# A change to a kernel

A Trainium2 kernel in Tile. Each change is traced through the code before it is run; then its result is given, and at the end why.

## The inputs

From the reference program:

~~~python
D_MODEL = 2048
BATCH = 1
SEQ = 256
DEPTH = 1
DEC_BATCH = 8
DEC_SEQ = 4
PAST_LEN = 1024
PAGE_SIZE = 128
D_FF = 5632
RMS_EPS = 1e-6
RW_HEADS = 16
RW_HEAD_DIM = 64
RW_DIM = RW_HEADS * RW_HEAD_DIM
RW_LORA_W = 64
RW_LORA_A = 64
RW_LORA_G = 128
RW_PROJ = 3 * RW_DIM + RW_LORA_W + RW_LORA_A + RW_LORA_G
RW_LN_EPS = 64e-5
NSA_HEADS = 8
NSA_KV_HEADS = 2
NSA_HPG = NSA_HEADS // NSA_KV_HEADS
NSA_HEAD_DIM = 128
NSA_DIM = NSA_HEADS * NSA_HEAD_DIM
NSA_KV_DIM = NSA_KV_HEADS * NSA_HEAD_DIM
CMP_BLOCK = 32
CMP_HID = 256
SEL_BLOCK = 64
TOP_N = 16
WINDOW = 512
N_BUCKETS = 32
REL_MAX_EXACT = 16
REL_MAX_DIST = 1024
Q_BLOCK = 128
NEG_BIG = -1e30
FORCE_BONUS = 1e4
IN_COLS = RW_PROJ + NSA_DIM + 6 * NSA_KV_DIM + 3 * NSA_HEADS + 2 * D_MODEL
kernel_name = "rwkv7_nsa_parallel_macaron_step"
~~~

The reference program's inputs, by name, type and shape:

~~~text
x_prompt: float32 [1, 256, 2048]
x_sample: float32 [8, 4, 2048]
cache_kv: float32 [1, 80, 128, 4, 2, 128]
cache_win: float32 [1, 8, 512, 2, 2, 128]
state_rwkv: float32 [1, 8, 16, 64, 64]
state_shift: float32 [1, 8, 3328]
page_table: int32 [8, 8]
ffn1_pre_g: float32 [1, 2048]
ffn1_post_g: float32 [1, 2048]
ffn1_w1: float32 [1, 2048, 5632]
ffn1_w3: float32 [1, 2048, 5632]
ffn1_w2: float32 [1, 5632, 2048]
mix_pre_g: float32 [1, 2048]
mix_post_g: float32 [1, 2048]
w_in: float32 [1, 2048, 10008]
rw_mu: float32 [1, 3328]
rw_w0: float32 [1, 1024]
rw_w2: float32 [1, 64, 1024]
rw_a0: float32 [1, 1024]
rw_a2: float32 [1, 64, 1024]
rw_g2: float32 [1, 128, 1024]
rw_k_k: float32 [1, 1024]
rw_k_a: float32 [1, 1024]
rw_r_k: float32 [1, 16, 64]
rw_lnx_w: float32 [1, 1024]
rw_lnx_b: float32 [1, 1024]
cmp_pe: float32 [1, 32, 2, 128]
cmp_w1: float32 [1, 2, 4096, 256]
cmp_w2: float32 [1, 2, 256, 128]
w_br_rw: float32 [1, 1024, 2048]
w_br_nsa: float32 [1, 1024, 2048]
w_out: float32 [1, 2048, 2048]
ffn2_pre_g: float32 [1, 2048]
ffn2_post_g: float32 [1, 2048]
ffn2_w1: float32 [1, 2048, 5632]
ffn2_w3: float32 [1, 2048, 5632]
ffn2_w2: float32 [1, 5632, 2048]
rel_bias: float32 [32, 8]
~~~

## The kernel

This version passes the check below. Parts that the changes do not touch are left out, as marked.

~~~python
from contextlib import ExitStack
import numpy as np
import concourse.bass as bass
import concourse.tile as tile
from concourse import mybir
F32 = mybir.dt.float32
F32R = mybir.dt.float32r
I32 = mybir.dt.int32
AF = mybir.ActivationFunctionType
OP = mybir.AluOpType
AX = mybir.AxisListType
PSUM = bass.MemoryType.PSUM
DRAM = bass.MemoryType.DRAM
D = 2048
KT = 16
NP = 256
NS = 32
NT = NP + NS
NB = 8
FF_PARTS = (16, 16, 12)
DECAY_SCALE = 0.5 * float(np.exp(-0.5))
NEG = -1e30
EPS = 1e-6
LN_EPS = 64e-5
QSCALE = 128 ** -0.5
CH = 9
VEC = {}
# ... lines 28 to 32 left out
NVEC = _c
BUCKET_LO = list(range(16)) + [16, 21, 27, 35, 46, 59, 77, 99, 128, 166, 216, 280, 363, 470, 609, 790]
class Ctx:
    pass
def setup(tc, ctx, a):
    nc = tc.nc
    K = Ctx()
    K.tc, K.nc, K.a, K.ctx = tc, nc, a, ctx
    K.queue, K.rate, K.credit = [], 1.0, 0.0
    K.ticks, K.hold = 0, 0
    K.gang = Gang(K)
    K.ahead = lambda: tc.high_priority(offset=4000)
    K.cst = ctx.enter_context(tc.tile_pool(name="cst", bufs=1))
    K.ps = ctx.enter_context(tc.tile_pool(name="ps", bufs=1, space=PSUM))
    K.xnp = ctx.enter_context(tc.tile_pool(name="xnp", bufs=1))
    K.st = ctx.enter_context(tc.tile_pool(name="st", bufs=1))
    K.vec = K.cst.tile([128, NVEC], F32, name="vec")
    nc.sync.dma_start(K.vec, a["vec"])
    K.cg = K.cst.tile([128, CG_W], F32, name="cg")
    K.ident = K.cg[:, 0:128]
    K.mean = K.cg[:, 128:256]
    K.eps = K.cst.tile([128, 2], F32, name="eps")
    nc.vector.memset(K.eps[:, 0:1], EPS)
    nc.vector.memset(K.eps[:, 1:2], LN_EPS)
    K.xhi = K.xnp.tile([128, KT, NT], F32R, name="xhi")
    K.xlo = K.xnp.tile([128, KT, NT], F32R, name="xlo")
    return K
CG_W = 256
def granule(K, src, w=256, n=4):
    nc = K.nc
    raw = K.st.tile([128, 4, 256], F32, name="raw", bufs=3)[:, :n, :w]
    K.last_dma = nc.sync.dma_start(raw, src)
    for q in range(0, n, 2):
        r = raw[:, q:q + 2]
        hi = K.st.tile([128, 2, 256], F32R, name="whi", bufs=4)[:, :, :w]
        nc.scalar.copy(hi, r)
        lo = K.st.tile([128, 2, 256], F32R, name="wlo", bufs=4)[:, :, :w]
        nc.vector.tensor_sub(lo, r, hi.bitcast(F32))
        for k in range(2):
            yield q + k, hi[:, k], lo[:, k]
# ... lines 73 to 86 left out
def force(K):
    r = step(K)
    if r is None:
        K.ticks = K.hold
    return r is not False
def order(K, ins, first):
    K.tc.add_manual_dep(ins, first.name, mybir.DependencyInfo(mybir.DependencyClass.NoSync, mybir.DependencyReason.DATA),
                        reason="order")
class Gang:
    def __init__(self, K):
        self.K, self.on = K, False
        self.block, self.pos = None, 0
        self.ins, self.wrote, self.readers = [], {}, {}
        self.slots, self.dense, self.inside = {}, None, False
    @staticmethod
    def spans(x):
        ap = getattr(x, "bass_ap", None)
        if ap is None:
            return None
        steps = [(int(s), int(n)) for s, n in ap.ap]
        width, rows = int(np.prod(ap.tensor.shape[1:])), steps[0][1]
        base = int(ap.offset)
        part, off = base // width, base % width
        cols = np.array([off])
        for s, n in steps[1:]:
            cols = (cols[:, None] + s * np.arange(n)[None]).ravel()
        return ap.tensor.name, width, slice(part // 32, (part + rows + 31) // 32), cols
    def local(self, x):
        ap = getattr(x, "bass_ap", None)
        return ap is not None and getattr(ap.tensor, "_space", DRAM) != DRAM
# ... lines 117 to 155 left out
    def close(self):
# ... lines 157 to 162 left out
        for at, need in found:
# ... lines 164 to 169 left out
            for v in sorted(need - have):
                self.K.tc.add_manual_dep(self.ins[first][0], self.ins[v][0].name,
# ... lines 172 to 174 left out
def follow(K, ins, first):
    K.tc.add_manual_dep(ins.ins, first.ins.name,
                        mybir.DependencyInfo(mybir.DependencyClass.NoSync, mybir.DependencyReason.DATA), reason="order")
def tick(K):
    K.ticks += 1
    K.credit = min(K.credit + K.rate, max(K.rate, 2.0))
    while K.credit >= 1:
        K.credit -= 1
        if not step(K):
            K.credit = 0.0
def drain(K, left=0):
    while len(K.queue) > left and force(K):
        pass
def chain(*gens):
    for g in gens:
        yield from g
# ... lines 191 to 207 left out
def dense_multi(K, specs, xhi, xlo, nm=2, before=None):
    nc = K.nc
    w = 128 * nm
    accs = [[K.ps.tile([128, 512], F32, name="acc", bufs=4)[:, :NT] for _ in range(nm)] for _ in specs]
    n = len(specs[0])
    for gi in range(n):
# ... lines 214 to 227 left out
def dense(K, grans, xhi, xlo, nm=2):
    return dense_multi(K, [grans], xhi, xlo, nm)[0]
def split_scaled(K, x, hi, lo, g):
    nc = K.nc
    a = nc.scalar.activation(hi, x, AF.Copy, scale=g)
    nc.vector.scalar_tensor_tensor(lo, x, g, hi.bitcast(F32), op0=OP.mult, op1=OP.subtract)
    return a
def split(K, x, hi, lo):
    nc = K.nc
    nc.scalar.copy(hi, x)
    nc.vector.tensor_sub(lo, x, hi.bitcast(F32))
class SumSq:
    def __init__(self, K, pool):
        self.K, self.pool = K, pool
        self.acc, self.last = None, []
    def add(self, x, last=False):
        nc = self.K.nc
        if self.acc is None:
            self.acc = self.pool.tile([128, NT], F32, name="ssacc", bufs=2)
            return nc.scalar.square(self.acc, x)
        sq = self.pool.tile([128, NT], F32, name="sq", bufs=3)
        ins = nc.scalar.square(sq, x)
        if last:
            self.last.append(sq)
        else:
            nc.gpsimd.tensor_tensor(self.acc, self.acc, sq, op=OP.add)
        return ins
    def rstd(self, out, copy=True):
        K = self.K
# ... lines 257 to 259 left out
        for i, t in enumerate(parts):
            for q in range(4):
                nc.tensor.matmul(p[32 * q:32 * q + 32], K.mean[:, 0:32], t[:, 72 * q:72 * q + 72], start=i == 0,
                                 stop=i == len(parts) - 1, tile_position=(0, 32 * q))
        s = self.pool.tile([128, 72], F32, name="std", bufs=1)
        nc.scalar.activation(s, p, AF.Sqrt, bias=K.eps[:, 0:1])
        nc.vector.reciprocal(s, s)
        r = pst(K, "pv")[:, :NT]
        for q in range(4):
            nc.tensor.matmul(r[:, 72 * q:72 * q + 72], K.ident[:, 32 * q:32 * q + 1].to_broadcast([128, 128]), s,
                             start=True, stop=True)
# ... lines 271 to 273 left out
def sqrt_table(K, ss):
    d = ss.pool.tile([128, 1], F32, name="sqrt0", bufs=1)
    K.nc.scalar.activation(d, ss.acc[:, 0:1], AF.Sqrt)
def enter(K, x, pre, pool, rstd, load=None, upd=None):
    ss = SumSq(K, pool)
    g = K.vec[:, VEC[pre]]
    for gi in range(4):
        if load is not None:
            for kt in (4 * gi, 4 * gi + 2):
                K.nc.sync.dma_start(x[:, kt:kt + 2], load[:, kt:kt + 2])
            if gi == 2:
                K.nc.sync.dma_start(K.cg, K.a["cg"])
        for kt in range(4 * gi, 4 * gi + 4):
            if upd is not None:
                upd(kt)
            last = split_scaled(K, x[:, kt], K.xhi[:, kt], K.xlo[:, kt], g[:, kt:kt + 1])
            if kt < 8:
                done = last
        if gi == 3:
            for kt in range(KT):
                sq = ss.add(x[:, kt], kt >= KT - 2)
                if load is not None:
                    follow(K, sq, done)
            ss.rstd(rstd)
        yield
def post_norm(K, x, u, ss, pool):
    nc = K.nc
    rp = pool.tile([128, NT], F32, name="rpost", bufs=1)
    rps = ss.rstd(rp, copy=False)
    def mul(eng, s, r):
        return eng.tensor_tensor(u[:, s], u[:, s], r[:, None, :].to_broadcast([128, s.stop - s.start, NT]), op=OP.mult)
    def add(eng, s):
        return eng.tensor_tensor(x[:, s], x[:, s], u[:, s], op=OP.add)
    return mul, add, rp, rps
def updater(K, x, u, ss, pool):
    nc = K.nc
    mul, add, rp, rps = post_norm(K, x, u, ss, pool)
    last = []
    def upd(kt):
        if kt < 4:
            m = mul(nc.vector, slice(kt, kt + 1), rp if kt else rps)
            if kt:
                follow(K, m, last[-1])
            else:
                nc.scalar.copy(rp, rps)
            last.append(add(nc.vector, slice(kt, kt + 1)))
        elif kt % 2 == 0:
            s = slice(kt, kt + 2)
            mul(nc.gpsimd, s, rp)
            add(nc.vector, s)
# ... lines 324 to 328 left out
    def pair(eng, s, r, queue):
        m = mul(eng, s, r)
        if eng in last:
            follow(K, m, last[eng])
        elif r is rps:
            nc.scalar.copy(rp, rps)
        last[eng] = add(eng, s)
        queue.dma_start(y[:, s], x[:, s])
# ... lines 337 to 342 left out
def first_pair(K, w1, b1, w3, b3, before):
    return dense_multi(K, [[w1[b1, g] for g in range(4)], [w3[b3, g] for g in range(4)]], K.xhi, K.xlo, before=before)
def ffn(K, first, w1, w3, w2, post, pool, rstd):
    tc, nc = K.tc, K.nc
    f = pool.tile([128, KT, NT], F32, name="f")
    hhi = pool.tile([128, 16, NT], F32R, name="hhi")
    hlo = pool.tile([128, 16, NT], F32R, name="hlo")
    gh = pool.tile([128, KT], F32, name="gh", bufs=1)
    nc.scalar.mul(gh, K.vec[:, VEC[post]], 0.5)
    ss = SumSq(K, pool)
    def up(a1, blk):
        us = []
        for m in range(2):
            t = pool.tile([128, NT], F32, name="ut", bufs=3)
            nc.vector.tensor_tensor(t, a1[m], rstd, op=OP.mult)
            nc.scalar.activation(t, t, AF.Silu)
            nc.gpsimd.tensor_tensor(t, t, rstd, op=OP.mult)
            us.append(t)
        return us
    t0 = 0
    for part, nt in enumerate(FF_PARTS):
        for b in range(nt // 2):
# ... lines 365 to 373 left out
            for m in range(2):
                h = pool.tile([128, NT], F32, name="uh", bufs=2)
# ... lines 376 to 394 left out
CR_W = 616
def cr_const():
# ... lines 397 to 403 left out
    for i, w in ((0, np.ones((32, 32), np.float32)), (1, seq)):
# ... lines 405 to 409 left out
        c[:, 288 + 64 * i:352 + 64 * i] = np.tile(blk, (2, 1))
    for b in range(NB):
        own = (s // 4 == b).astype(np.float32)
        c[:, 416 + b] = np.tile(own, 4)
# ... lines 414 to 418 left out
def shift_evac(K, M, acc, ti, pool):
    nc = K.nc
    P = pool.tile([128, 297], F32, name="P", bufs=4)
    nc.gpsimd.memset(P[:, 0:1], 0.0)
    nc.gpsimd.tensor_copy(P[:, 257:297:5], M.shin[:, ti, :])
    nc.vector.tensor_tensor(P[:, 1:257], acc[:, :NP], M.rstd[:, :NP], op=OP.mult)
    ps = P[:, 257:297].rearrange("p (b t) -> p b t", t=5)[:, :, 1:5]
    nc.vector.tensor_tensor(ps, acc[:, NP:].rearrange("p (b t) -> p b t", t=4),
                            M.rstd[:, NP:].rearrange("p (b t) -> p b t", t=4), op=OP.mult)
    nc.gpsimd.tensor_copy(M.shout[:, ti, :], P[:, 256:297:5])
    return P
def shift_mix(K, M, P, ti, out, pool):
    nc = K.nc
    d = pool.tile([128, 296], F32, name="d", bufs=2)
    nc.gpsimd.tensor_tensor(d, P[:, 0:296], P[:, 1:297], op=OP.subtract)
    mu = K.vec[:, VEC["mu"]][:, ti:ti + 1]
    nc.vector.scalar_tensor_tensor(out[:, :NP], d[:, :NP], mu, P[:, 1:257], op0=OP.mult, op1=OP.add)
    ps = P[:, 257:297].rearrange("p (b t) -> p b t", t=5)[:, :, 1:5]
    ds = d[:, NP:].rearrange("p (b t) -> p b t", t=5)[:, :, 1:5]
    nc.vector.scalar_tensor_tensor(out[:, NP:].rearrange("p (b t) -> p b t", t=4), ds, mu, ps,
                                   op0=OP.mult, op1=OP.add)
def rwkv_prep(K, M, pool):
    nc, a = K.nc, K.a
    vec = lambda n: K.vec[:, VEC[n]]
    cr = pool.tile([128, CR_W], F32, name="cr")
    nc.gpsimd.dma_start(cr, a["cr"])
    M.shin = pool.tile([128, 26, 8], F32, name="shin")
    nc.gpsimd.dma_start(M.shin, a["shin"])
    M.shout = pool.tile([128, 26, 9], F32, name="shout")
    wl = [pool.tile([128, 1024], F32R, name="lw%d" % e) for e in range(2)]
# ... lines 449 to 452 left out
    H = [slice(0, 64), slice(64, 128)]
    for e in range(2):
        nc.scalar.copy(wl[e][H[e]], lr[0][H[e]])
        nc.scalar.copy(wl[e][H[1 - e]], lr[1][H[1 - e]])
        nc.vector.tensor_sub(wl[e][H[1 - e]], lr[1][H[1 - e]], wl[e][H[1 - e]].bitcast(F32))
    lx = [pool.tile([128, NT], F32R, name="lx%d" % e) for e in range(2)]
    ll = pool.tile([128, NT], F32R, name="ll")
    half = pool.tile([128, 4, 8], F32, name="half")
# ... lines 461 to 464 left out
    l24 = pool.tile([128, NT], F32, name="l24")
    c9 = lambda t: t.rearrange("p (c t) -> p c t", t=32)
    V = Ctx()
    def t288(name, bufs=1):
        return pool.tile([128, NT], F32, name=name, bufs=bufs)
    vts = [pool.tile([128, 10, 64], F32, name="v%d" % i) for i in range(2)]
    for v in vts:
        nc.gpsimd.memset(v[:, :, 32:64], 0.0)
    def transposes(src, dst):
# ... lines 474 to 476 left out
        for j in range(4):
            with K.ahead():
                K.nc.tensor.transpose(p0[:, 128 * j:128 * j + 128], flat[:, 128 * j:128 * j + 128], K.ident)
        with K.ahead():
            K.nc.tensor.transpose(p1, src[:, 8], K.ident)
        p4 = p0.rearrange("p (j e d) -> p j e d", j=4, e=2)
        for e in range(2):
            for q in range(2):
                eng = nc.scalar.copy if q == e else nc.vector.tensor_copy
                eng(dst[64 * e:64 * e + 64, q:8:2], p4[64 * q:64 * q + 64, :, e])
            nc.scalar.copy(dst[64 * e:64 * e + 64, 8], p1[:, 64 * e:64 * e + 64])
    def gen_lora(P):
        shift_mix(K, M, P[0], 24, l24, pool)
        nc.scalar.activation(l24[0:64], l24[0:64], AF.Tanh)
        for e in range(2):
            for d in range(2):
                nc.scalar.copy(lx[e][H[d]], l24[H[e]])
            nc.vector.tensor_sub(ll[H[e]], l24[H[e]], lx[e][H[e]].bitcast(F32))
        x25 = t288("x25")
        shift_mix(K, M, P[1], 25, x25, pool)
        nc.scalar.activation(x25, x25, AF.Tanh, scale=0.5)
        nc.vector.tensor_scalar(M.sg, x25, 0.5, 0.5, op0=OP.mult, op1=OP.add)
        yield
    def gen_k(j, P):
        V.ks, V.kxs, V.avs, V.pxs, V.kbs = [], [], [], [], []
        sqs = []
        for i in range(2):
# ... lines 504 to 509 left out
            nc.scalar.activation(sq, k, AF.Square, scale=vec("k_k")[:, hp:hp + 1])
            V.ks.append(k), V.kxs.append(kx), sqs.append(sq)
        yield
        pas, V.lws = [], []
        for i in range(2):
            hp = 2 * j + i
            pa = pst(K, "sc")[:, :NT]
            pz = pst(K, "pv" if i else "tp")[:, :NT]
            ws = slice(hp * 128, hp * 128 + 128)
            for e, p in ((1, pa), (0, pz)):
                with K.ahead():
                    K.nc.tensor.matmul(p, wl[e][:, ws], lx[e], start=True, stop=False)
                with K.ahead():
                    K.nc.tensor.matmul(p, wl[e][H[e], ws], ll[H[e]], start=False, stop=True)
            pas.append((pa, pz))
        for i in range(2):
            hp = 2 * j + i
# ... lines 527 to 534 left out
            nc.gpsimd.tensor_tensor(V.ks[i], V.ks[i], m, op=OP.mult)
            V.avs.append(av), V.lws.append(lw)
        yield
        ssp = pst(K, "pv")[:, :72]
        for i in range(2):
            for q in range(4):
                with K.ahead():
                    K.nc.tensor.matmul(ssp[32 * q:32 * q + 32], cr[:, 552 + 32 * i:584 + 32 * i],
                                     sqs[i][:, 72 * q:72 * q + 72], start=i == 0, stop=i == 1, tile_position=(0, 32 * q))
        inv = pool.tile([128, 72], F32, name="inv")
        nc.vector.tensor_scalar(inv, ssp, 1e-24, None, op0=OP.max)
        nc.scalar.activation(inv, inv, AF.Sqrt)
        nc.vector.reciprocal(inv, inv)
        yield
        for i in range(2):
            hp = 2 * j + i
            pb = pst(K, "tp")[:, :NT]
            for q in range(4):
                for e in range(2):
                    sel = K.ident[:, 32 * q + 2 * i + e:32 * q + 2 * i + e + 1].to_broadcast([128, 64])
                    with K.ahead():
                        K.nc.tensor.matmul(pb[64 * e:64 * e + 64, 72 * q:72 * q + 72], sel, inv, start=True, stop=True,
                                         tile_position=(0, 64 * e))
            lw = V.lws[i]
            kk, av, k = V.kxs[i], V.avs[i], V.ks[i]
            nc.vector.tensor_tensor(kk, kk, pb, op=OP.mult)
            nc.gpsimd.tensor_tensor(av, kk, av, op=OP.mult)
            cs = t288("cs")
            nc.vector.tensor_tensor_scan(cs, cr[:, 0:288], lw, 0.0, op0=OP.mult, op1=OP.add)
            nc.gpsimd.tensor_tensor(lw, cs, lw, op=OP.subtract)
            px = t288("px", 2)
            nc.scalar.activation(px, cs, AF.Exp)
            nc.scalar.activation(cs, cs, AF.Exp, scale=-1.0)
            nc.scalar.activation(lw, lw, AF.Exp)
            nc.vector.tensor_tensor(M.KR[:, hp, :, 32:64], c9(lw), c9(kk), op=OP.mult)
            kb = pool.tile([128, CH, 64], F32, name="kb", bufs=2)
            nc.vector.tensor_tensor(kb[:, :, 0:32], c9(cs), c9(k), op=OP.mult)
            nc.gpsimd.tensor_tensor(kb[:, :, 32:64], c9(cs), c9(av), op=OP.mult)
            nc.gpsimd.tensor_copy(M.PC[:, hp, 0:8], px[:, 31:256:32])
            nc.gpsimd.tensor_copy(M.PC[:, hp, 8:16], px[:, 259:288:4])
            V.pxs.append(px), V.kbs.append(kb)
            yield
    def gen_r(j, P):
        rks = []
        for i in range(2):
# ... lines 580 to 584 left out
            nc.vector.scalar_tensor_tensor(rk, r, vec("r_k")[:, hp:hp + 1], V.ks[i], op0=OP.mult, op1=OP.mult)
            rks.append(rk)
        yield
        for i in range(2):
            hp = 2 * j + i
            kb = V.kbs[i]
            pb = pst(K, "tp")[:, :NT]
            with K.ahead():
                K.nc.tensor.matmul(pb, cr[:, 424:552], rks[i], start=True, stop=True)
            nc.scalar.copy(M.bv[:, hp], pb)
            p0 = K.ps.tile([128, 8, 64], F32, name="sc", bufs=2)
            p1 = pst(K, "pv")[:, :64]
            for c in range(CH):
                for e in range(2):
                    s = slice(64 * e, 64 * e + 64)
                    with K.ahead():
                        K.nc.tensor.matmul(p0[s, c] if c < 8 else p1[s], kb[s, c], M.KR[s, hp, c], start=True, stop=True)
# ... lines 602 to 613 left out
    def gen_kbt(j):
        for i in range(2):
            hp = 2 * j + i
            transposes(V.kbs[i], M.KBT[:, hp])
            yield
    def gen_v(j, P):
        for i in range(2):
            hp = 2 * j + i
            v = t288("vn", 2)
            shift_mix(K, M, P[i], 16 + hp, v, pool)
            nc.gpsimd.tensor_tensor(M.bv[:, hp], M.bv[:, hp], v, op=OP.mult)
            nc.gpsimd.tensor_scalar(M.bv[:, hp], M.bv[:, hp], vec("lnx_b")[:, hp:hp + 1], None, op0=OP.add)
            nc.scalar.copy(vts[i][:, 0:9, 0:32], c9(v))
        yield
        for i in range(2):
            transposes(vts[i], M.UV[:, 2 * j + i])
            yield
    def proj(blk):
        acc = dense(K, [a["w_in"][blk, g] for g in range(4)], K.xhi, K.xlo)
        drain(K, 1)
        return acc
    def evac(acc, t0):
        return [shift_evac(K, M, acc[i], t0 + i, pool) for i in range(2)]
    acc, first = M.first
    K.rate = 2.0
# ... lines 639 to 644 left out
def rwkv_solve(K, M):
    tc, nc = K.tc, K.nc
    with tc.tile_pool(name="slv", bufs=1, side="right", reuse_waits="tile") as sp:
        nt = sp.tile([128, 32, 32], F32, name="nt")
        nc.gpsimd.dma_start(nt, M.nd.rearrange("e p c s t -> (e p c) s t"))
        xt = sp.tile([128, 32, 32], F32, name="xt")
        pr = sp.tile([128, 32, 32], F32, name="pr")
# ... lines 652 to 669 left out
def rwkv_core(K, M):
    tc, nc, a = K.tc, K.nc, K.a
    HS = [slice(0, 64), slice(64, 128)]
    LO = [slice(0, 32), slice(64, 96)]
    UP = [slice(32, 64), slice(96, 128)]
    def heads():
        for hp in range(8):
            for e in range(2):
                yield hp, e, slice(hp * 64, hp * 64 + 64)
    def av(m1, c, stop):
        for hp, e, cs in heads():
            with K.ahead():
                K.nc.tensor.matmul(m1[HS[e], cs], M.TT(LO[e], hp, c), M.UV[LO[e], hp, c, :], start=hp == 0, stop=stop,
                                 skip_group_check=True)
    def yout(m1, c, pool, m0=None):
# ... lines 685 to 696 left out
        mean = pool.tile([128, 8], F32, name="mean", bufs=2)
# ... lines 698 to 700 left out
        sq = pool.tile([128, 8, 64], F32, name="km", bufs=2)
        nc.scalar.square(sq, yv)
        nc.vector.tensor_reduce(M.var[:, c, :], sq, axis=AX.X, op=OP.add)
    def inv_std(c0, c1):
        v = M.var[:, c0:c1]
        nc.scalar.activation(v, v, AF.Sqrt, bias=K.eps[:, 1:2], scale=1.0 / 64)
        nc.vector.reciprocal(v, v)
    def scaled(c, eng):
        yv = M.UV[:, :, c, :]
        eng.tensor_tensor(yv, yv, M.var[:, c, :, None].to_broadcast([128, 8, 64]), op=OP.mult)
    finish = rwkv_gate(K, M, inv_std, scaled)
    with tc.tile_pool(name="rc", bufs=1, side="right", reuse_waits="tile") as pool:
        S = None
        s0 = [M.TA[:, :, hp, :] for hp in range(8)]
        def load_state(hp):
            follow(K, nc.sync.dma_start(s0[hp], a["state"][hp]), K.last_dma)
        m1 = pst(K, "sc")
        av(m1, 0, True)
        for c in range(8):
            if c:
# ... lines 721 to 724 left out
                SP = pool.tile([128, 8, 64], F32, name="SP", bufs=1)
                nc.gpsimd.tensor_tensor(SP, S, M.PC[:, :, c:c + 1].to_broadcast([128, 8, 64]), op=OP.mult)
            m1s = pool.tile([128, 512], F32, name="m1s", bufs=1)
# ... lines 728 to 743 left out
            Sn = pool.tile([128, 8, 64], F32, name="S", bufs=1)
# ... lines 745 to 749 left out
            S = Sn
# ... lines 751 to 758 left out
        m0 = pool.tile([128, 8, 64], F32, name="SP", bufs=1)
        for hp in range(8):
# ... lines 761 to 768 left out
            km = pool.tile([128, 8, 64], F32, name="km", bufs=2)
# ... lines 770 to 773 left out
        m1s = pool.tile([128, 512], F32, name="m1s", bufs=1)
# ... lines 775 to 788 left out
        W = M.KR.rearrange("p a c t -> p (a c t)")
        g2 = W[:, 0:1024]
        follow(K, nc.sync.dma_start(g2, a["rw_g2"]), K.last_dma)
        U8 = pool.tile([128, 8, 64], F32, name="S", bufs=1)
# ... lines 793 to 795 left out
        def states():
            for hp in range(8):
                sv = s0[hp]
                um = pool.tile([128, 8, 64], F32, name="km", bufs=2)
# ... lines 800 to 841 left out
CN = {}
# ... lines 843 to 847 left out
CN_W = _c
CN_B = CN["exch"].start
CN_A = CN["sel4"].start
OH_W = 1572
def bucket_rows(dist):
    d = np.maximum(np.asarray(dist), 0)
    b = np.searchsorted(np.array(BUCKET_LO), d, side="right") - 1
    return (b[None] == np.arange(32).reshape((32,) + (1,) * d.ndim)).astype(np.float32)
# ... lines 856 to 858 left out
    row = np.arange(128)
# ... lines 860 to 886 left out
def oh_sample():
    o = np.zeros((4, 32, OH_W), np.float32)
    for t in range(4):
        pos = 1024 + t
        d = np.concatenate([pos - np.arange(1024), pos - 512 - np.arange(512), pos - 31 - 32 * np.arange(32),
                            t - np.arange(4)])
        o[t] = bucket_rows(d)
    return o.reshape(128, OH_W)
def oh_prompt():
    m = np.arange(384)
    o = np.zeros((128, 384 + 512), np.float32)
    o[:32, :384] = bucket_rows(255 - m) * (m <= 255)
    q = np.arange(128)
    d = (np.arange(2) * 128)[:, None, None] + q[None, None, :] - (32 * np.arange(8) + 31)[None, :, None]
    o[:, 384:] = bucket_rows(d).reshape(32, 4, 4, 128).transpose(2, 0, 1, 3).reshape(128, 512)
    return o
def pst(K, name):
    return K.ps.tile([128, 512], F32, name=name, bufs=2 if name == "sc" else 1)
def cn(M, n):
    c = CN[n]
    return M.cnb[:, c] if c.stop <= CN_B else M.cna[:, c.start - CN_B:c.stop - CN_B]
def tables(K, M):
    tc, nc, a = K.tc, K.nc, K.a
    M.plp = tc.tile_pool(name="pl", bufs=1, side="left", reuse_waits="tile")
    pl = M.plp.__enter__()
    M.tlp = tc.tile_pool(name="tl", bufs=1, side="left", reuse_waits="tile")
    tl = M.tlp.__enter__()
    def load(dst, src):
        nc.gpsimd.dma_start(dst, src)
    M.cna = tl.tile([128, CN_A - CN_B], F32, name="cna")
    load(M.cna, a["cn"][:, CN_B:CN_A])
    M.cnb = pl.tile([128, CN_B], F32, name="cnb")
    load(M.cnb, a["cn"][:, 0:CN_B])
    rb = tl.tile([128, 8], F32, name="rb")
    rb2 = M.rb2 = tl.tile([128, 32], F32, name="rb2")
# ... lines 922 to 926 left out
    M.ohp = tl.tile([128, 384 + 512], F32, name="ohp")
    load(M.ohp, a["oh_p"])
    M.oh = tl.tile([128, OH_W], F32, name="oh")
    load(M.oh, a["oh_s"])
    M.pt = pl.tile([1, 64], I32, name="pt")
    load(M.pt, a["page_table"])
    yield 2
    bw = M.bw = tl.tile([128, 128], F32, name="bw")
# ... lines 935 to 943 left out
    tab = tl.tile([8, 384], F32, name="tab")
# ... lines 945 to 948 left out
def nsa_setup(K, M, pool, pa):
    tc, nc, a = K.tc, K.nc, K.a
    M.kct = pool.tile([128, 512], F32, name="kct")
    nc.gpsimd.dma_start(M.kct, M.kcd)
    M.vc = pool.tile([128, 4, 128], F32, name="vc")
    nc.gpsimd.dma_start(M.vc, M.vcd)
    M.hist, M.hist2 = [], []
    M.yn = pool.tile([128, 8, NT], F32, name="yn")
    M.gt = pool.tile([128, 2, 24], F32, name="gt")
    M.vt = pa.tile([128, 2, 4, 128], F32, name="vt")
    M.vn = pool.tile([32, 4, 128], F32, name="vn")
    M.gw = pool.tile([128, 4, 3], F32, name="gw")
    M.bc = pool.tile([128, 2, 8, 8], F32, name="bc")
    M.cs = pool.tile([128, 2, 8, 8], F32, name="cs")
    M.cst = pool.tile([128, 2, 3, 8], F32, name="cst")
    M.cmul = pool.tile([128, 16], F32, name="cmul")
    nc.gpsimd.tensor_copy(M.cmul, cn(M, "cmul"))
    M.SB = pool.tile([128, OH_W], F32, name="SB")
    M.NB = pool.tile([128, 4, 32], F32, name="NB")
    with tc.tile_pool(name="ns", bufs=1, side="right", reuse_waits="tile") as sp:
        gs = sp.tile([32, 24], F32, name="gs")
        bw, oh = M.bw, M.oh
        for i, (t0, n) in enumerate(((0, 128), (128, 128), (256, 32))):
# ... lines 972 to 976 left out
            for v in range(4):
                with K.ahead():
                    K.nc.tensor.transpose(p[:n, v * 128:v * 128 + 128], M.kv[:, (6, 7, 10, 11)[v], t0:t0 + n], K.ident)
            nc.scalar.copy(M.vt[:, i] if i < 2 else M.vn, p[:n].rearrange("p (v d) -> p v d", d=128))
        yield
        p = pst(K, "tp")
# ... lines 983 to 986 left out
        ge = sp.tile([128, 4, 3, 8], F32, name="ge")
        p3 = p[:, :96].rearrange("p (a h) -> p a h", h=8)
        nc.vector.tensor_tensor(ge.rearrange("p k r h -> p (k r) h"), p3,
                                cn(M, "hmask")[:, None, :].to_broadcast([128, 12, 8]), op=OP.mult)
        nc.vector.tensor_reduce(M.gw.rearrange("p k r -> p (k r)"), ge.rearrange("p k r h -> p (k r) h"), axis=AX.X,
                                op=OP.add)
# ... lines 993 to 1001 left out
        nc.vector.tensor_tensor(M.NB.rearrange("p k (b t) -> p (k b) t", t=4),
                                cn(M, "newmask").rearrange("p (k t) -> p k t", t=4),
                                M.SB[:, None, 1568:1572].to_broadcast([128, 32, 4]), op=OP.add)
        yield
def compress_new(K, M):
    tc, nc, a = K.tc, K.nc, K.a
    with tc.tile_pool(name="cp", bufs=1, side="left", reuse_waits="tile") as sp:
        pe = sp.tile([128, 2, 32], F32, name="pe")
        nc.gpsimd.dma_start(pe, a["cmp_pe"])
        cw2 = sp.tile([128, 2, 2, 128], F32, name="cw2")
        nc.gpsimd.dma_start(cw2, a["cmp_w2"])
        sel4 = sp.tile([128, 32], F32, name="sel4")
        nc.gpsimd.dma_start(sel4, a["cn"][:, CN["sel4"]])
        px = sp.tile([128, 528], F32, name="px")
        nc.gpsimd.memset(px[:, 512:528], 0.0)
        part = sp.tile([128, 256], F32, name="part")
        for k in range(2):
            for g in range(2):
                nc.gpsimd.tensor_tensor(px[:, 256 * g:256 * g + 256].rearrange("p (n l) -> p n l", l=32),
                                        M.kv[:, 2 * k + g, 0:256].rearrange("p (n l) -> p n l", l=32),
                                        pe[:, k, :][:, None, :].to_broadcast([128, 8, 32]), op=OP.add)
            for gi in range(8):
                raw = sp.tile([128, 4, 256], F32, name="craw", bufs=2)
                nc.gpsimd.dma_start(raw, a["cmp_w1"][k, gi])
                yield
                p = pst(K, "tp")[:, :256]
                for q in range(4):
                    with K.ahead():
                        K.nc.tensor.matmul(p[32 * q:32 * q + 32], px[:, gi * 4 + q:gi * 4 + q + 497:16], raw[:, q], start=True, stop=True,
                                         tile_position=(0, 32 * q))
                if gi:
                    nc.vector.tensor_tensor(part, p, part, op=OP.add)
                else:
                    nc.vector.tensor_copy(part, p)
            yield
            hid = sp.tile([128, 2, 16], F32, name="hid")
# ... lines 1038 to 1043 left out
            if k == 0:
# ... lines 1045 to 1048 left out
                nc.vector.tensor_copy(M.kcp[:, :, 0:8], pk.rearrange("p (g n) -> p g n", n=8))
            else:
                for g in range(2):
                    pk = pst(K, "tp")[0:8, :128]
# ... lines 1053 to 1056 left out
        yield
def page_loads(K, pt, dst, src, p0, hist, lag=6, pool=False):
    tc, nc = K.tc, K.nc
    n = dst.shape[1]
    eng, kind = (nc.gpsimd, mybir.EngineType.Pool) if pool else (nc.sync, mybir.EngineType.SP)
    ins, vals = nc.values_load_multi_w_load_instructions(pt[0:1, p0:p0 + n], engines=[kind], min_val=0,
                                                         max_val=src.shape[0] - 1)
    for q in ins:
        if not pool:
            follow(K, q, K.last_dma)
        if len(hist) >= lag:
            follow(K, q, hist[-lag])
    for i in range(n):
        hist.append(eng.dma_start(dst[:, i], src[bass.ds(vals[i], 1)].rearrange("a p f -> (a p) f")))
def compress_cache(K, M, sp):
    tc, nc, a = K.tc, K.nc, K.a
    pt = sp.tile([1, 64], I32, name="pt0")
    follow(K, nc.sync.dma_start(pt, a["page_table"]), K.last_dma)
    ppe = sp.tile([128, 2, 32], F32, name="pe0")
    follow(K, nc.sync.dma_start(ppe, a["cmp_pe"]), K.last_dma)
    cw2 = sp.tile([128, 2, 2, 128], F32, name="cw20")
    follow(K, nc.sync.dma_start(cw2, a["cmp_w2"]), K.last_dma)
    hist = []
    v8 = lambda t: t.rearrange("p (a b) -> p a b", b=8)
    for k in range(2):
        for s in range(2):
            raw = sp.tile([128, 32, 256], F32, name="craw", bufs=1)
# ... lines 1084 to 1088 left out
            for gi in range(8):
                for q, hi, lo in granule(K, a["cmp_w1"][k, gi]):
                    l = gi * 4 + q
                    pe = ppe[:, k, l:l + 1]
                    xh = sp.tile([128, 256], F32R, name="cxh", bufs=3)
                    xl = sp.tile([128, 256], F32R, name="cxl", bufs=3)
# ... lines 1095 to 1106 left out
            hid = sp.tile([128, 2, 256], F32, name="chid", bufs=1)
            if k == 0:
# ... lines 1109 to 1112 left out
                kc = sp.tile([128, 256], F32, name="kc", bufs=1)
                nc.vector.tensor_copy(kc, pk)
                nc.gpsimd.dma_start(M.kcd[:, 256 * s:256 * s + 256], kc)
            else:
# ... lines 1117 to 1122 left out
                for pk4 in range(2):
# ... lines 1124 to 1128 left out
                    vc = sp.tile([128, 128], F32, name="kc", bufs=1)
# ... lines 1130 to 1132 left out
def attn_prompt(K, M, pool):
    tc, nc, a = K.tc, K.nc, K.a
    bias = pool.tile([128, 8, 256], F32, name="bias")
    with tc.tile_pool(name="pa0", bufs=1, side="right", reuse_waits="tile") as sp:
        rb, oh = M.rb2, M.ohp
        hk = sp.tile([128, 8, 256], F32, name="hk")
# ... lines 1139 to 1156 left out
    M.biased = True
    units = [(qt, g, br) for qt in range(2) for g in range(2) for br in range(2)]
    def scores(qt, g, br):
# ... lines 1160 to 1162 left out
        s = pool.tile([128, 4, 256], F32, name="ps", bufs=2)[:, :, :nk]
        st = pool.tile([128, 3, 4], F32, name="pst", bufs=2)
# ... lines 1165 to 1183 left out
    for i, (qt, g, br) in enumerate(units):
# ... lines 1185 to 1188 left out
        for kt in range(qt + 1):
# ... lines 1190 to 1193 left out
            pt = pool.tile([128, 512], F32, name="ppt", bufs=2)
# ... lines 1195 to 1203 left out
def attn_prompt_cmp(K, M):
# ... lines 1205 to 1217 left out
    pt = pst(K, "tp")
# ... lines 1219 to 1221 left out
    pt = pt.rearrange("p (h g q n) -> p q g h n", h=4, g=2, q=2)
    for qt in range(2):
        s = M.cs[:, qt]
        st = M.cst[:, qt]
        b8 = lambda t: t[:, :, None].to_broadcast([128, 8, 8])
        nc.vector.tensor_tensor(s.rearrange("p (g h) n -> p g h n", g=2), pt[:, qt, :, :, 0:8],
                                M.bc[:, qt].rearrange("p (g h) n -> p g h n", g=2), op=OP.add)
        nc.vector.tensor_reduce(st[:, 0], s, axis=AX.X, op=OP.max)
        nc.vector.tensor_tensor(s, s, b8(st[:, 0]), op=OP.subtract)
        nc.scalar.activation(s, s, AF.Exp)
        nc.vector.tensor_tensor(s, s, M.cmul[:, 8 * qt:8 * qt + 8][:, None, :].to_broadcast([128, 8, 8]),
                                op=OP.mult)
        nc.vector.tensor_reduce(st[:, 1], s, axis=AX.X, op=OP.add)
# ... lines 1235 to 1237 left out
        nc.vector.tensor_tensor(s, s, b8(st[:, 2]), op=OP.mult)
        ss.append(s)
        yield
    for qt in range(2):
        pcts = []
        for g in range(2):
            p = pst(K, "tp")
            for h in range(4):
                with K.ahead():
                    K.nc.tensor.transpose(p[0:8, 128 * h:128 * h + 128], ss[qt][:, 4 * g + h], K.ident)
            pct = spare[0:8, 512 * g:512 * g + 512] if qt else spare[0:8, 1728 + 1152 * g:2240 + 1152 * g]
            nc.scalar.copy(pct, p[0:8])
            pcts.append(pct)
        yield
        for g in range(2):
# ... lines 1253 to 1258 left out
def sample_loads_k(K, M, pk, L):
    a = K.a
    L.k = []
    for i in range(2):
        b = 2 * pk + i
        for hf in range(2):
            kt = M.sl.tile([128, 4, 256], F32, name="ksel", bufs=4)
            for q in range(0, 4, 2):
                page_loads(K, M.pt, kt[:, q:q + 2], a["cache_sel"][:, 0], 8 * b + 4 * hf + q, M.hist)
                yield
            L.k.append(kt)
def sample_loads_w(K, M, pk, L):
    a = K.a
    L.wk = []
    for i in range(2):
        L.wk.append(M.q.rearrange("p a t -> p (a t)")[:, 1024 * i:1024 * i + 1024].rearrange("p (g k) -> p g k", g=2))
        follow(K, K.nc.sync.dma_start(L.wk[i], a["win_k"][2 * pk + i]), K.last_dma)
        yield
def sample_loads_v(K, M, pk, L):
    a = K.a
    L.v = []
    for i in range(2):
        b = 2 * pk + i
        for hf in range(2):
            vt = M.sl.tile([128, 4, 256], F32, name="vsel", bufs=4)
            page_loads(K, M.pt, vt, a["cache_sel"][:, 1], 8 * b + 4 * hf, M.hist2, pool=True)
            L.v.append(vt)
            yield
U32 = [slice(32 * u, 32 * u + 32) for u in range(4)]
def sample_dot(K, L, p, c0, n, rhs):
    for u in range(4):
        with K.ahead():
            K.nc.tensor.matmul(p[U32[u], c0:c0 + n], L.qp[:, u], rhs(u), start=True, stop=True, tile_position=(0, 32 * u))
def sample_max(K, L, s, r):
    nc = K.nc
    nc.vector.tensor_reduce(L.st[:, 0, r:r + 1], s, axis=AX.X, op=OP.max)
    nc.vector.tensor_scalar(L.st[:, 0, r:r + 1], L.st[:, 0, r:r + 1], -1.0, None, op0=OP.mult)
    nc.scalar.activation(s, s, AF.Exp, bias=L.st[:, 0, r:r + 1], accum_out=L.st[:, 1, r:r + 1])
def sample_inv(K, M, L, pk, r):
    nc = K.nc
    nc.vector.tensor_scalar(L.st[:, 1, r:r + 1], L.st[:, 1, r:r + 1], 1e-30, None, op0=OP.max)
    nc.vector.reciprocal(L.st[:, 1, r:r + 1], L.st[:, 1, r:r + 1])
    nc.vector.tensor_tensor(L.st[:, 2, r:r + 1], L.st[:, 1, r:r + 1], M.gw[:, pk, r:r + 1], op=OP.mult)
def sample_query(K, M, pool, pk, L):
    nc = K.nc
    L.qp = pool.tile([128, 4, 32], F32, name="qp", bufs=4)
    nc.gpsimd.memset(L.qp, 0.0)
    for u in range(4):
        b, g = 2 * pk + u // 2, u % 2
        nc.gpsimd.tensor_copy(L.qp[:, u, 0:16].rearrange("p (h t) -> p h t", t=4),
                              M.q[:, 4 * g:4 * g + 4, 256 + 4 * b:260 + 4 * b])
def sample_select(K, M, pool, pk, L):
    nc = K.nc
    L.st = pool.tile([128, 3, 3], F32, name="sst", bufs=3)
    L.e = pool.tile([128, 32], F32, name="ecmp", bufs=3)
# ... lines 1314 to 1320 left out
    im = pool.tile([128, 64], F32, name="im", bufs=2)
# ... lines 1322 to 1327 left out
    mn = pool.tile([128, 2], F32, name="mn", bufs=2)
    L.dr = dr = pool.tile([128, 14], F32, name="dr", bufs=3)
# ... lines 1330 to 1334 left out
def sample_scores(K, M, pool, pk, L):
    nc, wks = K.nc, L.wk
    S = pool.tile([128, 1600], F32, name="S", bufs=2)
# ... lines 1338 to 1344 left out
    for hf in range(2):
# ... lines 1346 to 1356 left out
    pcx = pool.tile([128, 4, 32], F32, name="pcx", bufs=2)
# ... lines 1358 to 1361 left out
    L.S, L.pcx = S, pcx
    yield 2
def sample_out(K, M, pool, pk, L):
    nc, a = K.nc, K.a
    U = U32
    S, st, pcx, wvs = L.S, L.st, L.pcx, []
    for i in range(2):
        wvs.append(pool.tile([128, 4, 256], F32, name="wv", bufs=2))
        nc.gpsimd.dma_start(wvs[i], a["win_v"][2 * pk + i].rearrange("(p j) f -> p j f", j=4))
    px = pool.tile([128, 384], F32, name="pxt", bufs=2)
# ... lines 1372 to 1381 left out
    def tr(src):
        p = pst(K, "sc")
        for j in range(4):
            with K.ahead():
                K.nc.tensor.transpose(p[:, 128 * j:128 * j + 128], src(j), K.ident)
        pt = pool.tile([128, 4, 128], F32, name="spt", bufs=2)
        nc.scalar.copy(pt, p.rearrange("p (j r) -> p j r", j=4))
        return pt
    def pv(br, pt, rhs):
        for j in range(4):
            for u in range(4):
                with K.ahead():
                    K.nc.tensor.matmul(po[U[u], 128 * br:128 * br + 128], pt[:, j, U[u]], rhs(u, j),
                                     start=False, stop=False, skip_group_check=True, tile_position=(0, 32 * u))
# ... lines 1396 to 1413 left out
    o = pool.tile([128, 128], F32, name="o", bufs=2)
# ... lines 1415 to 1428 left out
def window_out(K, M):
    nc, a = K.nc, K.a
    for b in range(NB):
        follow(K, nc.gpsimd.dma_start(M.o["winK"][b, :, :, 0:508], a["win_k"][b, :, :, 4:512]), K.last_dma)
        yield
        follow(K, nc.gpsimd.dma_start(M.o["winV"][b, 0:508], a["win_v"][b, 4:512]), K.last_dma)
        yield
def side_work(K, M, rp):
    tc, nc = K.tc, K.nc
    pool = lambda name: tc.tile_pool(name=name, bufs=1, side="right", reuse_waits="tile")
    M.biased = False
    core = rwkv_core(K, M)
    def scan():
        K.rate = 2.0
        yield from rwkv_solve(K, M)
        K.rate = 2.0
        for mark in core:
            if mark == "tail":
                break
            yield
    yield from interleave(K, scan(), chain(compress_new(K, M), tables(K, M)))
    K.rate = 2.5
    def prompt():
        yield from core
        rp.__exit__(None, None, None)
        M.np = pool("np")
        np_ = M.np.__enter__()
        M.pa = pool("pa")
        pa = M.pa_ = M.pa.__enter__()
        yield from nsa_setup(K, M, np_, pa)
        yield from attn_prompt(K, M, pa)
    L = [Ctx() for _ in range(4)]
    M.sl = None
    sl = M.slp = tc.tile_pool(name="sl", bufs=1, side="left", reuse_waits="tile")
    def first():
        while not M.biased:
            yield 1
        M.sl = sl.__enter__()
        yield from sample_loads_k(K, M, 0, L[0])
        yield from sample_loads_v(K, M, 0, L[0])
    yield from interleave(K, prompt(), first())
    M.pa.__exit__(None, None, None)
    K.rate = 4.0
    with pool("sa") as sa:
        for pk in range(4):
# ... lines 1474 to 1478 left out
        for pk in range(4):
# ... lines 1480 to 1487 left out
def gate(K, M, blk):
    nc, a = K.nc, K.a
    acc = dense(K, [a["w_in"][blk, g] for g in range(4)], K.xhi, K.xlo)
    g = M.nq.tile([128, 2, NT], F32, name="gev", tag="g", bufs=3)
    for m in range(2):
        nc.vector.tensor_tensor(g[:, m], acc[m], M.rstd, op=OP.mult)
    nc.scalar.activation(g, g, AF.Tanh, scale=0.5)
    nc.gpsimd.tensor_scalar(g, g, 0.5, 0.5, op0=OP.mult, op1=OP.add)
    return g
class Parts:
    def __init__(self, K, M):
        self.K, self.M, self.t = K, M, {}
        self.hi, self.lo = Part(self, 0), Part(self, 1)
    def get(self, kt):
        if kt not in self.t:
            hi, lo = (self.M.sl.tile([128, NT], F32R, name=n, bufs=4) for n in ("yhi", "ylo"))
            split(self.K, self.M.bv[:, kt], hi, lo)
            self.t[kt] = hi, lo
        return self.t[kt]
class Part:
    def __init__(self, parts, i):
        self.parts, self.i = parts, i
    def __getitem__(self, at):
        return self.parts.get(at[1])[self.i]
def branch(K, w, j, g, hi, lo):
    acc = dense(K, [K.a[w][j, i] for i in range(2)], hi, lo)
    for m in range(2):
        K.nc.vector.tensor_tensor(g[:, m], acc[m], g[:, m], op=OP.mult)
def mixer(K, M):
    tc, nc, a = K.tc, K.nc, K.a
    pool = lambda name, side="right": tc.tile_pool(name=name, bufs=1, side=side, reuse_waits="tile")
    rp_cm = pool("rp")
    rp = rp_cm.__enter__()
    M.cr = rp.tile([128, 8], F32, name="crb")
    nc.gpsimd.dma_start(M.cr, a["cr"][:, 416:424])
    M.KR = rp.tile([128, 8, CH, 64], F32, name="KR")
    TA = rp.tile([128, 8, 8, 64], F32, name="TT")
    TB = rp.tile([128, 8, 64], F32, name="TB")
    M.TA, M.TB = TA, TB
    M.TT = lambda r, hp, c, cols=slice(0, 64): TA[r, hp, c, cols] if c < 8 else TB[r, hp, cols]
    M.KBT = rp.tile([128, 8, CH, 64], F32, name="KBT")
    M.UV = rp.tile([128, 8, CH, 64], F32, name="UV")
    M.PC = rp.tile([128, 8, 16], F32, name="PC")
    M.var = rp.tile([128, CH, 8], F32, name="var")
    def proj(blk):
        return dense(K, [a["w_in"][blk, g] for g in range(4)], K.xhi, K.xlo)
# ... lines 1534 to 1538 left out
    with pool("nq", "left") as M.nq:
        M.q = M.nq.tile([128, 8, NT], F32, name="q")
        M.kv = M.nq.tile([128, 12, NT], F32, name="kv")
        M.ng = M.nq.tile([24, NT], F32, name="ng")
        M.kcp = M.nq.tile([128, 2, 32], F32, name="kcp")
        nc.gpsimd.memset(M.kcp, 0.0)
        M.vcp = M.nq.tile([8, 2, 128], F32, name="vcp")
# ... lines 1546 to 1557 left out
        nc.scalar.activation(M.ng, M.ng, AF.Tanh, scale=0.5)
        nc.vector.tensor_scalar(M.ng, M.ng, 0.5, 0.5, op0=OP.mult, op1=OP.add)
# ... lines 1560 to 1579 left out
        M.mg = pool("mg")
        mg = M.mg.__enter__()
        M.ghi = mg.tile([128, KT, NT], F32R, name="ghi")
        M.glo = mg.tile([128, KT, NT], F32R, name="glo")
        for j in range(8):
            g = M.nq.tile([128, 2, NT], F32, name="gld", tag="g", bufs=3)
            nc.sync.dma_start(g, M.sg_nsa[j])
            r = M.nq.tile([128, 2, NT], F32, name="mld", tag="g", bufs=3)
# ... lines 1588 to 1591 left out
def body(tc, a, o):
    nc = tc.nc
    with ExitStack() as ctx:
        K = setup(tc, ctx, a)
        M = Ctx()
        M.o = o
        pool = lambda name, side="left": tc.tile_pool(name=name, bufs=1, side=side, reuse_waits="tile")
        dr = ctx.enter_context(tc.tile_pool(name="dr", bufs=1, space=DRAM))
        M.nd = dr.tile([2, 8, 8, 32, 32], F32, name="nd")
        M.xd = dr.tile([128, 32, 32], F32, name="xd")
        M.td = dr.tile([8, 384], F32, name="td")
        M.kcd = dr.tile([128, 512], F32, name="kcd")
        M.vcd = dr.tile([128, 4, 128], F32, name="vcd")
        M.sg_nsa = dr.tile([8, 128, 2, NT], F32, name="sgnsa")
        M.mrg = dr.tile([8, 128, 2, NT], F32, name="mrg")
        xs = dr.tile([128, KT, NT], F32, name="xs")
        M.rstd = K.cst.tile([128, NT], F32, name="rstdm")
        with pool("x1") as xp, pool("cc", "right") as cc, pool("fp") as fp:
            x = xp.tile([128, KT, NT], F32, name="x")
            rstd = fp.tile([128, NT], F32, name="rstd")
# ... lines 1612 to 1620 left out
        with pool("mid") as M.mid:
            M.bv = M.mid.tile([128, 8, NT], F32, name="bv")
            M.sg = M.mid.tile([128, NT], F32, name="sg")
# ... lines 1624 to 1626 left out
        with pool("x2") as xp:
            x = xp.tile([128, KT, NT], F32, name="x")
            rstd = xp.tile([128, NT], F32, name="rstd2")
            for q in range(4):
                nc.sync.dma_start(x[:, 4 * q:4 * q + 4], xs[:, 4 * q:4 * q + 4])
            with pool("fo") as fo:
                f = fo.tile([128, KT, NT], F32, name="f")
# ... lines 1634 to 1651 left out
def blocks(w, nb=256):
    k, n = w.shape
    return np.ascontiguousarray(w.reshape(k // 512, 4, 128, n // nb, nb).transpose(3, 0, 2, 1, 4))
def feat(v):
    return np.asarray(v).reshape(-1, 128).T
def cg_const():
    c = np.zeros((128, CG_W), np.float32)
    c[:, 0:128] = np.eye(128)
    c[:, 128:256] = 1.0 / D
    return c
# ... lines 1662 to 1705 left out
OUTS = {
# ... lines 1707 to 1714 left out
def kernel(**inputs):
# ... lines 1716 to 1719 left out
    for name, v in lay_out(inputs).items():
        arrays[f"in_{name}_dram"] = v
        a[name] = nc.dram_tensor(f"in_{name}_dram", v.shape, mybir.dt.from_np(v.dtype), kind="ExternalInput").ap()
    for name, shape in OUTS.items():
        o[name] = nc.dram_tensor(f"out_{name}_dram", shape, F32, kind="ExternalOutput").ap()
# ... lines 1725 to 1732 left out
    sp = r["rwkv_p"].reshape(2, 64, 8, 64).transpose(2, 0, 3, 1).reshape(16, 64, 64)
# ... lines 1734 to 1740 left out
~~~

## The check

Each version is built for the chip and then run in the instruction-level simulator with its race detector on. The run must end, and the outputs must be finite and agree with the reference within bounds. A version can fail by a data race, a semaphore race, a deadlock, NaN or inf, wrong values, a read of memory that it has not written, or a refusal by the build. The simulator fills memory that was never written with NaN and refuses most reads of bytes that still belong to an earlier tile. Tile gives a tile its slot at its first write; tiles of one tag take their slots in the order in which the code first writes them, while other ready work may be reordered; a deadlock over slots is found when the kernel is built.

## Change 1, to the kernel above

~~~diff
--- before.py
+++ after.py
@@ -266,8 +266,9 @@
         nc.vector.reciprocal(s, s)
         r = pst(K, "pv")[:, :NT]
         for q in range(4):
-            nc.tensor.matmul(r[:, 72 * q:72 * q + 72], K.ident[:, 32 * q:32 * q + 1].to_broadcast([128, 128]), s,
-                             start=True, stop=True)
+            rows = slice(32 * q, 32 * q + 32)
+            nc.tensor.matmul(r[:, 72 * q:72 * q + 72], K.ident[rows, 32 * q:32 * q + 1].to_broadcast([32, 128]), s[rows],
+                             start=True, stop=True, tile_position=(32 * q, 0))
         if copy:
             nc.scalar.copy(out, r)
         return r
@@ -456,7 +457,9 @@
         nc.scalar.copy(wl[e][H[1 - e]], lr[1][H[1 - e]])
         nc.vector.tensor_sub(wl[e][H[1 - e]], lr[1][H[1 - e]], wl[e][H[1 - e]].bitcast(F32))
     lx = [pool.tile([128, NT], F32R, name="lx%d" % e) for e in range(2)]
-    ll = pool.tile([128, NT], F32R, name="ll")
+    ll = [pool.tile([128, NT], F32R, name="ll%d" % e) for e in range(2)]
+    for e in range(2):
+        nc.vector.memset(ll[e].bitcast(F32), 0.0)
     half = pool.tile([128, 4, 8], F32, name="half")
     nc.vector.tensor_scalar(half[:, 0], vec("w0"), 0.5, None, op0=OP.mult)
     nc.vector.tensor_scalar(half[:, 1], vec("a0"), 0.5, None, op0=OP.mult)
@@ -491,7 +494,7 @@
         for e in range(2):
             for d in range(2):
                 nc.scalar.copy(lx[e][H[d]], l24[H[e]])
-            nc.vector.tensor_sub(ll[H[e]], l24[H[e]], lx[e][H[e]].bitcast(F32))
+            nc.vector.tensor_sub(ll[e][H[e]], l24[H[e]], lx[e][H[e]].bitcast(F32))
         x25 = t288("x25")
         shift_mix(K, M, P[1], 25, x25, pool)
         nc.scalar.activation(x25, x25, AF.Tanh, scale=0.5)
@@ -520,7 +523,7 @@
                 with K.ahead():
                     K.nc.tensor.matmul(p, wl[e][:, ws], lx[e], start=True, stop=False)
                 with K.ahead():
-                    K.nc.tensor.matmul(p, wl[e][H[e], ws], ll[H[e]], start=False, stop=True)
+                    K.nc.tensor.matmul(p, wl[e][:, ws], ll[e], start=False, stop=True)
             pas.append((pa, pz))
         for i in range(2):
             hp = 2 * j + i
@@ -551,10 +554,11 @@
             pb = pst(K, "tp")[:, :NT]
             for q in range(4):
                 for e in range(2):
-                    sel = K.ident[:, 32 * q + 2 * i + e:32 * q + 2 * i + e + 1].to_broadcast([128, 64])
+                    rows = slice(32 * q, 32 * q + 32)
+                    sel = K.ident[rows, 32 * q + 2 * i + e:32 * q + 2 * i + e + 1].to_broadcast([32, 64])
                     with K.ahead():
-                        K.nc.tensor.matmul(pb[64 * e:64 * e + 64, 72 * q:72 * q + 72], sel, inv, start=True, stop=True,
-                                         tile_position=(0, 64 * e))
+                        K.nc.tensor.matmul(pb[64 * e:64 * e + 64, 72 * q:72 * q + 72], sel, inv[rows], start=True,
+                                           stop=True, tile_position=(32 * q, 64 * e))
             lw = V.lws[i]
             kk, av, k = V.kxs[i], V.avs[i], V.ks[i]
             nc.vector.tensor_tensor(kk, kk, pb, op=OP.mult)
@@ -1020,15 +1024,19 @@
                 nc.gpsimd.tensor_tensor(px[:, 256 * g:256 * g + 256].rearrange("p (n l) -> p n l", l=32),
                                         M.kv[:, 2 * k + g, 0:256].rearrange("p (n l) -> p n l", l=32),
                                         pe[:, k, :][:, None, :].to_broadcast([128, 8, 32]), op=OP.add)
-            for gi in range(8):
-                raw = sp.tile([128, 4, 256], F32, name="craw", bufs=2)
-                nc.gpsimd.dma_start(raw, a["cmp_w1"][k, gi])
-                yield
+            for gi in range(0, 8, 2):
+                raws = []
+                for h in range(2):
+                    raws.append(sp.tile([128, 4, 256], F32, name="craw", bufs=2))
+                    nc.gpsimd.dma_start(raws[h], a["cmp_w1"][k, gi + h])
+                yield 2
                 p = pst(K, "tp")[:, :256]
-                for q in range(4):
-                    with K.ahead():
-                        K.nc.tensor.matmul(p[32 * q:32 * q + 32], px[:, gi * 4 + q:gi * 4 + q + 497:16], raw[:, q], start=True, stop=True,
-                                         tile_position=(0, 32 * q))
+                for h in range(2):
+                    for q in range(4):
+                        l = 4 * (gi + h) + q
+                        with K.ahead():
+                            K.nc.tensor.matmul(p[32 * q:32 * q + 32], px[:, l:l + 497:16], raws[h][:, q], start=h == 0,
+                                               stop=h == 1, tile_position=(0, 32 * q))
                 if gi:
                     nc.vector.tensor_tensor(part, p, part, op=OP.add)
                 else:
@@ -1264,7 +1272,8 @@
         for hf in range(2):
             kt = M.sl.tile([128, 4, 256], F32, name="ksel", bufs=4)
             for q in range(0, 4, 2):
-                page_loads(K, M.pt, kt[:, q:q + 2], a["cache_sel"][:, 0], 8 * b + 4 * hf + q, M.hist)
+                page_loads(K, M.pt, kt[:, q:q + 2], a["cache_sel"][:, 0], 8 * b + 4 * hf + q,
+                           M.hist if pk else M.hist2, pool=pk == 0)
                 yield
             L.k.append(kt)
 def sample_loads_w(K, M, pk, L):
~~~

### Trace

1. The diff, hunk by hunk.
- Hunk 1, `rstd`: four broadcast matmuls into PSUM tile `r` (tag "pv") go from K=128 to K=32. Operands `K.ident[rows, ...]`, `s[rows]`, `tile_position=(32 * q, 0)`.
- Hunk 2, `rwkv_prep`: `ll` becomes two [128, 288] F32R tiles, each zeroed by a VectorE memset through an F32 view.
- Hunk 3, `gen_lora`: the residual goes to `ll[e][H[e]]`.
- Hunk 4, `gen_k`: the second matmul into `pa`/`pz` contracts over 128 rows.
- Hunk 5, `gen_k`: eight matmuls into `pb` (tag "tp") go to K=32, `tile_position=(32 * q, 64 * e)`.
- Hunk 6, `compress_new`: two "craw" tiles per trip (`bufs=2`), accumulated in `p` (tag "tp").
- Hunk 7, `sample_loads_k`: for pk=0 the "ksel" page loads move to the GpSimd queue and to `M.hist2`.

2. Hunk 1, values and operands. `s` is [128, 72] and is written whole by the Sqrt activation and the reciprocal before any read. Old form: column 32q of the identity selects partition 32q of `s`. New form, q=0: rows 0..31, column 0, the one is at local row 0, partition 0 selected. q=2: rows 64..95, column 64, partition 64. q=3: rows 96..127, column 96, partition 96. The same numbers result. Both operands start at partition 32q and the output at partition 0, which matches `(32 * q, 0)`. The Trainium skill, page "TensorE: Matmul & The Clock Gate", requires that match at 0/32/64/96, and it holds for q=0..3.

3. Hunk 1, destination. `r = pst(K, "pv")[:, :NT]`, and `pst` gives one [128, 512] F32 tile: 2048 bytes per partition, one bank.
- q=0: row tile 0, columns 0..71, bytes 0..287, partitions 0..127.
- q=1: row tile 32, bytes 288..575, partitions 0..127.
- q=2: row tile 64, bytes 576..863.
- q=3: row tile 96, bytes 864..1151.

All four lie in one bank, on all four quadrants. Before the change all four used the full 128 rows, a single row tile. Is anything between them now? The loop body holds only the slice and the matmul. The column ranges are disjoint, so no data dependency links one matmul to the next, and no `follow` or `order` call is added. They are adjacent on the TensorE queue with inputs ready at the same moment, after `nc.vector.reciprocal(s, s)`. Tile gives two TensorE instructions into one bank queue order only, without a completion wait.

The TensorE page cited in step 2 says matmuls start and end in program order, yet those on different row tiles overlap, starting a few nanoseconds apart. The Trainium skill, page "PSUM — Partial Sum Buffer", says different row tiles may not access one bank at once, that software must synchronise them, and that such writes into one bank and quadrant raise the collision error at 4 or more fp32 columns. Each matmul here writes 72. This is an unordered PSUM bank conflict, present on every schedule. The bodies of `Gang` that might add dependencies are left out; the printed `add_manual_dep` helpers `order` and `follow` use NoSync edges, which give order and no completion wait.

4. When is it met? `enter` calls `ss.rstd(rstd)` at `gi == 3`, for the first norm of the kernel. That comes before `rwkv_prep`, `compress_new` and the sample loads, so this place precedes all other hunks.

5. Hunks 2 and 3. Who writes `ll[e]` before the matmul reads all 128 partitions? The memset covers the whole tile, and `tensor_sub` later overwrites half `H[e]`. Both run on VectorE, and Tile orders the write after write and the TensorE read. Inputs of the subtraction, `l24[H[e]]` and `lx[e][H[e]]`, start on the same partition. Space grows by 288 × 4 = 1152 bytes per partition; the total cannot be formed from the printed lines. One open point: an F32R tile that feeds a matmul is now written in part through `bitcast(F32)` by a memset. The Trainium skill does not say whether the build accepts that producer, so a refusal remains a minor possibility.

6. Hunk 4, values. Old: sum over rows `H[e]` of `wl[e]` times `ll`. New: the same sum plus rows `H[1 - e]` of `wl[e]` times zero. Those rows are written by `nc.scalar.copy(wl[e][H[1 - e]], ...)` and the following `tensor_sub`, and the first matmul already reads them, so they are finite and add 0. Both matmuls into `p` now use the full row range, with `start=True` then `start=False`. The sum is unchanged and this pair has one row tile.

7. Hunk 5. Selector column is 32q + 2i + e with 2i + e in 0..3, inside rows 32q..32q+31. For i=1, q=3, e=1: column 99, local row 3, partition 99 of `inv`, as before. Tile position (96, 64) matches operand start 96 and output start 64. Destination: q=0, e=0 writes partitions 0..63, bytes 0..287 of the "tp" bank from row tile 0. q=0, e=1 writes partitions 64..127 from the same row tile, different quadrants, which is allowed. q=1, e=0 writes partitions 0..63, bytes 288..575 from row tile 32, two instructions after the first and in the same bank and quadrants. The fault of step 3 appears again, later in the program.

8. Hunk 6, indices. gi = 0, 2, 4, 6. gi=0: l = 0..7. gi=6, h=1, q=3: l = 31, slice 31:528:16, 32 elements ending at 527, inside `px` [128, 528], whose tail is zeroed. All l in 0..31 are covered once. Accumulation: h=0 starts four groups, one per quadrant 32q; each start clears bits only in its own quadrant, so h=1 with `start=False` adds onto its own group. `if gi:` still copies at gi=0 and adds afterwards. All matmuls use row tile 0, on different column tiles.

Slots: two "craw" tiles are live, `bufs=2`. Both are read by the trip's own matmuls, and the next trip's loads take the slots after that release; no third tile is needed first. No `yield` lies between `pst(K, "tp")` and its evacuation. `yield 2` is handled in `step` and `interleave`, which are left out; `tables` yields 2 through the same `chain`. This hunk loses overlap only.

9. Hunk 7. pk=0: four "ksel" tiles, two calls each, p0 = 0, 2, 4, 6 for b=0 and 8..14 for b=1, n=2. With `pool=True` the index loads and DMAs are both on GpSimd, registers and use on one engine. `M.hist2` is created in `nsa_setup`, which `prompt` runs before `attn_prompt` sets `M.biased`, and `first` holds on that flag. The `follow` to `hist[-lag]` joins instructions of the same queue, backwards in program order, so no cycle forms from it. The dropped `follow(K, q, K.last_dma)` was a NoSync ordering with no data behind it. Readers of `kt` get their DMA waits from Tile.

10. Weighing. Values are preserved in every hunk, and all new reads have writers. Ranked by what is met first: the four row-tiled matmuls into the "pv" bank in `rstd` (step 3), certain on every schedule and reached at the first norm; then the same conflict in `pb` (step 7). A build refusal over the memset through an F32 view, or over space, is possible but not shown by the printed lines. The forecast is a failure by PSUM bank conflict between TensorE writes from different row tiles.

Verdict before the run: it fails with a data race (chance of passing: 14 in 100).

### Result

The version failed with a data race.

~~~text
PsumBankConflict: PSUM bank conflict (core 0): PE WRITE(pv_407) and the earlier PE WRITE(pv_407) both use PSUM bank 6, partitions 0-31, and nothing orders them: the earlier instruction is PE instruction #170 and engine PE is only synchronized with PE instructions through #157. PSUM collision: two Tensor Engine matmuls from different row tiles (stationary operands at SBUF partitions 0 and 32, tiling mode 32x128) write the same PSUM bank quadrant (partitions 0-127 and 0-127) without ordering. The PE array runs different row tiles of one tiling mode concurrently; on trn2 this is NRT error 1004 (PSUM_COLLISION) at 4 or more fp32 columns per matmul and silently wrong sums at 1-2 columns.
Prior Instruction I-408 :  PE Matmult wait:S[DVE_49]>=35 out=[dt.float32@pv_407_set:[[512, 128], [1, 72]]] in=[dt.float32@std_404_set:[[72, 32], [1, 72]], dt.float32@cg_69_set:[[256, 32], [0, 128]]] start_tensor_calc=True stop_tensor_calc=True tile_size=(32, 128) tile_position=(0, 0) 
Current Instruction I-409 :  PE Matmult out=[dt.float32@pv_407_set+72:[[512, 128], [1, 72]]] in=[dt.float32@std_404_set+2304:[[72, 32], [1, 72]], dt.float32@cg_69_set+8224:[[256, 32], [0, 128]]] start_tensor_calc=True stop_tensor_calc=True tile_size=(32, 128) tile_position=(32, 0) 
~~~

## Trying a fix

Step 3 found this: I-408 and I-409 are q=0 and q=1 of `rstd`, row tiles 0 and 32, both writing `pv_407`. Tags "acc", "sc", "tp" and "pv" fill eight banks, so full-row contraction must return. Step 7's `pb` needs the same.

~~~diff
--- before.py
+++ after.py
@@ -267,7 +267,6 @@
         r = pst(K, "pv")[:, :NT]
         for q in range(4):
-            rows = slice(32 * q, 32 * q + 32)
-            nc.tensor.matmul(r[:, 72 * q:72 * q + 72], K.ident[rows, 32 * q:32 * q + 1].to_broadcast([32, 128]), s[rows],
-                             start=True, stop=True, tile_position=(32 * q, 0))
+            nc.tensor.matmul(r[:, 72 * q:72 * q + 72], K.ident[:, 32 * q:32 * q + 1].to_broadcast([128, 128]), s,
+                             start=True, stop=True)
         if copy:
             nc.scalar.copy(out, r)
@@ -555,9 +554,8 @@
             for q in range(4):
                 for e in range(2):
-                    rows = slice(32 * q, 32 * q + 32)
-                    sel = K.ident[rows, 32 * q + 2 * i + e:32 * q + 2 * i + e + 1].to_broadcast([32, 64])
+                    sel = K.ident[:, 32 * q + 2 * i + e:32 * q + 2 * i + e + 1].to_broadcast([128, 64])
                     with K.ahead():
-                        K.nc.tensor.matmul(pb[64 * e:64 * e + 64, 72 * q:72 * q + 72], sel, inv[rows], start=True,
-                                           stop=True, tile_position=(32 * q, 64 * e))
+                        K.nc.tensor.matmul(pb[64 * e:64 * e + 64, 72 * q:72 * q + 72], sel, inv, start=True, stop=True,
+                                         tile_position=(0, 64 * e))
             lw = V.lws[i]
             kk, av, k = V.kxs[i], V.avs[i], V.ks[i]
~~~

Both broadcasts again use all 128 rows, so every write into `r` and `pb` comes from one row tile and queue order suffices. No tile or byte is added. The padded `ll` product, the paired "craw" loads and the Pool page loads stay and were not yet reached by the run. A race or a wait cycle in the page loads or in the left-out `interleave` could still show, but their printed lines look sound, so passing is likelier. Chance of passing: 77 in 100.

The patched version passed the check.

The run confirms the restored row tiles together with hunks 2 to 4, 6 and 7; it was not run on a chip. The patch cures the fault and gives up hunks 1 and 5 whole, the 32-row contractions. "must return" is too strong: real completion waits between row tiles would also order the writes. No run met the `pb` conflict, so that half of the patch is not proven alone.

## Why change 1 failed

The rule is that different row tiles of one tiling mode may not write one PSUM bank and quadrant without synchronisation; TensorE queue order does not supply it. It comes from the message and agrees with the PSUM page that step 3 cites. At 72 columns per matmul a chip would likely be harmed too (not run).

Before the change the bank was shared as well, protected by the 128-row contraction: one row tile, writes in issue order.

The trace in hindsight. Step 3 decided it, and its account of shared bank and missing wait holds. It left the `Gang` bodies unjudged; the later matmul having no wait in the message settles that no completion wait was added there. Step 4's placing at the first norm leaned on left-out lines of `body`; the low instruction numbers make it likely. Step 5's doubts, the memset through `bitcast(F32)` and the space, are settled by the patched version, which keeps both and passed. Step 8's reading of `yield 2` rested on the left-out `step` and `interleave`; the pass bears out that it is safe here, and says nothing of overlap. Step 7's conflict in `pb` was never reached: not run.

To carry over. When a change shrinks a matmul's contraction below 128 rows and gives matmuls with no completion wait between them different row values in `tile_position`, check whether their outputs share a PSUM bank and quadrant. Disjoint columns of one tile do not separate them, and TensorE queue order does not keep different row tiles from overlapping.
